# A change to a kernel

A Trainium2 kernel in Tile for eight cores. Each change is traced through the code before it is run; then its result is given, and at the end why.

## The inputs

From the reference program:

~~~python
D_MODEL = 1024
BATCH = 1
SEQ = 512
DEPTH = 2
GRID_W = 64
CTX_LEN = 256
N_MIXERS = 4
NORM_EPS = 1e-6
ROPE_THETA = 10000.0
HEAD_DIM = 64
BLOCK = 128
NEG_INF = -1e30
DIFF_HEADS = D_MODEL // (2 * HEAD_DIM)
DIFF_V_DIM = 2 * HEAD_DIM
DIFF_QK_WIDTH = 2 * DIFF_HEADS * HEAD_DIM
DIFF_V_WIDTH = DIFF_HEADS * DIFF_V_DIM
SHORT_CONV_W = 3
WIN_Q_HEADS = D_MODEL // HEAD_DIM
WIN_KV_HEADS = 4
WIN_GROUP = WIN_Q_HEADS // WIN_KV_HEADS
WINDOW = 128
SPAN = BLOCK + 2 * WINDOW
CONF_CONV_W = 31
D_FF = -(-(8 * D_MODEL) // (3 * 256)) * 256
kernel_name = "hybrid_interleaved_diffusion_block"
_drawn_inputs = setup_float32
def setup_float32(seed: int = 0) -> dict:
    key = jax.random.key(0)
    keys = iter(jax.random.split(key, 48))
    def nrm(shape, std):
        return jax.random.normal(next(keys), shape, jnp.float32) * std
    def gain(shape):
        return 1.0 + nrm(shape, 0.05)
    d = D_MODEL
    n_a, n_b, n_c, n_d = (_n_layers_of(k) for k in range(N_MIXERS))
    return {
        "x": nrm((BATCH, SEQ, d), 1.0),
        "c": nrm((BATCH, d), 1.0),
        "ctx": nrm((BATCH, CTX_LEN, d), 1.0),
        "c_ctx": nrm((d,), 1.0),
        "ada_w": nrm((DEPTH, d, 6 * d), 0.5 * d ** -0.5),
        "ada_b": nrm((DEPTH, 6 * d), 0.02),
        "norm1": gain((DEPTH, d)),
        "norm2": gain((DEPTH, d)),
        "ffn_w_gate_up": nrm((DEPTH, d, 2 * D_FF), d ** -0.5),
        "ffn_w_down": nrm((DEPTH, D_FF, d), D_FF ** -0.5),
        "diff_w_qkv": nrm((n_a, d, 2 * DIFF_QK_WIDTH + DIFF_V_WIDTH), d ** -0.5),
        "diff_w_o": nrm((n_a, DIFF_V_WIDTH, d), DIFF_V_WIDTH ** -0.5),
        "diff_q_norm": gain((n_a, HEAD_DIM)),
        "diff_k_norm": gain((n_a, HEAD_DIM)),
        "diff_lam_q1": nrm((n_a, HEAD_DIM), 0.1),
        "diff_lam_k1": nrm((n_a, HEAD_DIM), 0.1),
        "diff_lam_q2": nrm((n_a, HEAD_DIM), 0.1),
        "diff_lam_k2": nrm((n_a, HEAD_DIM), 0.1),
        "diff_subln": gain((n_a, DIFF_V_DIM)),
        "sc_w_in": nrm((n_b, d, 3 * d), d ** -0.5),
        "sc_conv_w": nrm((n_b, SHORT_CONV_W, d), SHORT_CONV_W ** -0.5),
        "sc_w_out": nrm((n_b, d, d), d ** -0.5),
        "win_w_qkv": nrm((n_c, d, (WIN_Q_HEADS + 2 * WIN_KV_HEADS) * HEAD_DIM), d ** -0.5),
        "win_w_o": nrm((n_c, d, d), d ** -0.5),
        "win_q_norm": gain((n_c, HEAD_DIM)),
        "win_k_norm": gain((n_c, HEAD_DIM)),
        "win_sink": nrm((n_c, WIN_Q_HEADS), 0.5),
        "cf_w_pw1": nrm((n_d, d, 2 * d), d ** -0.5),
        "cf_b_pw1": nrm((n_d, 2 * d), 0.01),
        "cf_dw_w": nrm((n_d, CONF_CONV_W, d), CONF_CONV_W ** -0.5),
        "cf_dw_b": nrm((n_d, d), 0.01),
        "cf_ln_g": gain((n_d, d)),
        "cf_ln_b": nrm((n_d, d), 0.01),
        "cf_w_pw2": nrm((n_d, d, d), d ** -0.5),
        "cf_b_pw2": nrm((n_d, d), 0.01),
    }
def setup_float32(seed=0):
    import zlib
    import numpy as np
    out = dict(_drawn_inputs(seed))
    spreads = {}
    factors = {'diff_q_norm': 8.0,
     'diff_k_norm': 8.0,
     'diff_lam_q1': 200.0,
     'diff_lam_k1': 3.383,
     'diff_lam_q2': 3.51,
     'diff_subln': 4.124,
     'norm2': 3.703}
    for name, (base, spread) in spreads.items():
        noise = np.random.default_rng([zlib.crc32(name.encode()), seed]).standard_normal(out[name].shape)
        drawn = base * np.exp(spread * noise) if base else spread * noise
        out[name] = jnp.asarray(drawn.astype(out[name].dtype))
    for name, factor in factors.items():
        out[name] = (out[name] * factor).astype(out[name].dtype)
    return out
def setup_inputs():
    return {k: jnp.asarray(v).astype(jnp.bfloat16) for k, v in setup_float32(0).items()}
~~~

## The kernel

This version passes the check below. Parts that the changes do not touch are left out, as marked.

~~~python
from contextlib import ExitStack
import math
import numpy as np
import ml_dtypes
import concourse.bass as bass
from concourse import mybir
BF = mybir.dt.bfloat16
F32 = mybir.dt.float32
HF = mybir.dt.float16
ACT = mybir.ActivationFunctionType
ALU = mybir.AluOpType
AX = mybir.AxisListType
ENG = mybir.EngineType
NOSYNC = mybir.DependencyInfo(mybir.DependencyClass.NoSync, mybir.DependencyReason.DATA)
SYNC = mybir.DependencyInfo(mybir.DependencyClass.Sync, mybir.DependencyReason.DATA)
P = 128
NC = 8
GROUPS = [list(range(NC))]
EPS = 1e-6
LAM_INIT = 0.2
TAB_LE = "natural_log_exp_and_others"
TAB_SILU = "silu_and_others"
def input_shard_spec():
    return {"ffn_w_down": (None, ("core_a", "core_b", "hbm"), None)}
# ... lines 25 to 41 left out
def kernel(tc, ins, outs):
    with tc.manual_schedule(engines={ENG.PE, ENG.Activation, ENG.DVE}):
        _body(tc, ins, outs)
def _body(tc, ins, outs):
# ... lines 46 to 56 left out
    def T(shape, dt, name):
        return pools[0].tile(shape, dt, name=name, tag=name)
    def K(shape, dt, name):
        return sb.tile(shape, dt, name=name)
    def after(inst, prev, kind=NOSYNC):
        tc.add_manual_dep(inst.ins, prev.ins.name, kind, reason="order")
    gates = {}
    def gate(name, inst):
        for l in gates.get(name, ()):
            after(l, inst, SYNC)
    queue = []
    def ld(dst, src, win=None, lim=3):
        l = nc.sync.dma_start(out=dst, in_=src)
        if queue:
            after(l, queue[-1])
        if len(queue) >= lim:
            after(l, queue[-lim], SYNC)
        queue.append(l)
        if win:
            gates.setdefault(win, []).append(l)
        return l
    def kp(src):
        return src.rearrange("(k p) c -> p k c", p=P)
    xa = T([P, 6, 1024], BF, "xa")
    own = T([96, 1024], BF, "own")
    cm = K([P, 4, P], BF, "cm")
    ada0 = T([P, 8, 256], BF, "ada0")
    cr = T([16, P], BF, "cr")
    va = T([112, P], BF, "va")
    vb = T([21, P], BF, "vb")
    ct = T([P, 2, 64], F32, "ct")
    wqkv = T([P, 8, 384], BF, "wqkv")
    W = ins["diff_w_qkv"][0]
# ... lines 90 to 98 left out
    nc.scalar.dma_start(out=ct[:], in_=ct_d[:])
    ld(own[0:64], ins["x"][0, bass.ds(pid * 64, 64), :], lim=99)
    ld(own[64:96], ins["ctx"][0, bass.ds(pid * 32, 32), :], lim=99)
    ld(ada0[:], kp(ins["ada_w"][0][:, bass.ds(pid * 256, 256)]), lim=99)
    nc.gpsimd.dma_start(out=va[0:16], in_=ins["norm1"].rearrange("l (k p) -> (l k) p", p=P))
    nc.gpsimd.dma_start(out=va[16:112], in_=ins["ada_b"].rearrange("l (k p) -> (l k) p", p=P))
    nc.gpsimd.dma_start(out=vb[0:16], in_=ins["norm2"].rearrange("l (k p) -> (l k) p", p=P))
    nc.gpsimd.dma_start(out=vb[16:17], in_=ins["diff_subln"][:])
    nc.gpsimd.dma_start(out=vb[17:18].rearrange("o (a c) -> o a c", a=2), in_=ins["diff_q_norm"][0:1, :].unsqueeze(1).broadcast_to([1, 2, 64]))
    nc.gpsimd.dma_start(out=vb[18:19].rearrange("o (a c) -> o a c", a=2), in_=ins["diff_k_norm"][0:1, :].unsqueeze(1).broadcast_to([1, 2, 64]))
    for j, n in enumerate(("diff_lam_q1", "diff_lam_q2", "diff_lam_k1", "diff_lam_k2")):
        nc.gpsimd.dma_start(out=vb[19 + j // 2:20 + j // 2, 64 * (j % 2):64 * (j % 2) + 64], in_=ins[n][0:1, :])
    for i in (2, 3):
        ld(xa[:, i:i + 1, :], xsrc[:, i:i + 1, :], lim=99)
    for i in range(2):
        ld(xa[:, 4 + i:5 + i, :], csrc[:, i:i + 1, :])
    def qk_cols(j):
        for m in range(2):
            c0 = (1 - j) * 128 + 64 * m
            ld(wqkv[:, :, c0:c0 + 64], kp(W[:, bass.ds(pid * 64 + (j * 1024 + m * 512), 64)]), lim=4)
# ... lines 119 to 130 left out
    def load_gu(l, win=None):
        g = wgu[l]
        for j in range(4):
            for q in range(2):
                ld(g[:, 2 * j:2 * j + 2, q * 352:(q + 1) * 352],
                   kp(ins["ffn_w_gate_up"][l][256 * j:256 * j + 256, bass.ds(pid * 352 + q * 2816, 352)]), win)
    def load_d(l, win=None):
        for j in range(3):
            w = 96 if j == 2 else 128
            ld(wd[l][0:w, j, :], ins["ffn_w_down"][l][j * P:j * P + w, :], win)
# ... lines 141 to 157 left out
    load_d(1, "B")
    ident, perm, bones, ones = (cm[:, j, :] for j in range(4))
    epst = K([P, 2], F32, "epst")
    nc.vector.memset(epst[:, 0:1], EPS)
    nc.vector.memset(epst[:, 1:2], -math.log(8.0))
    zz = K([P, 512], BF, "zz")
    nc.vector.memset(zz[:], 0.0)
    wp = [None]
    def warm(n, w=512, pw=None):
        if pw is None:
            pw = wp[0].tile([P, 512], F32, name="pw", tag="bk")
        for _ in range(n):
            nc.tensor.matmul(pw[:, 0:w], lhsT=zz[:, 0:P], rhs=zz[:, 0:w], start=True, stop=True)
    def gather(dst, src, pat="R p f -> S p R f"):
        with tc.collective(replica_groups=GROUPS, shared_outs=[dst], sems=1) as cc:
            (s,) = cc.sems
            inc = cc.remote_dma_broadcast_einops(dst, src, remote_sem=s, repeat=pat)
            cc.wait_inc(s, inc, acquire=[dst])
            return cc.last_trigger
    with tc.psum_pool(name="pa", bufs=4) as pa:
        wp[0] = pa
        def bank(name, dt=F32, shape=None, pool=None):
            return (pool or pa).tile(shape or [P, 512], dt, name=name, tag="bk")
        warm(3)
        cs = T([P, 2, 8, 64], F32, "cs")
        exps = []
        for p0 in (0, 32, 64, 96):
            sl = slice(p0, p0 + 32)
            if p0 % 64 == 0:
                src = ct[sl, :, 0:8].unsqueeze(3).broadcast_to([32, 2, 8, 64])
            else:
                src = ct[sl].unsqueeze(2).broadcast_to([32, 2, 8, 64])
            exps.append((cs[sl], src))
        cos, sin = (cs[:, j].rearrange("p r c -> p (r c)") for j in range(2))
        xT = T([P, 8, 512], BF, "xT")
        xcT = T([P, 8, 256], HF, "xcT")
        mA_s = T([P, 4], F32, "mA_s")
        rw_s = T([3, 96], HF, "rw_s")
        rwg = T([3, 8, 96], HF, "rwg")
        mA = T([P, 8, 4], F32, "mA")
        ew = T([3, P], BF, "ew")
        sel = T([3, 1], BF, "sel")
        e2 = T([96, 3], HF, "e2")
        br = [T([3, P], HF, f"br{j}") for j in range(3)]
        nc.vector.memset(ew[:], 64.0 * EPS)
        nc.vector.memset(ew[0:2], 0.0)
        nc.vector.memset(sel[:], 0.0)
        nc.vector.memset(sel[0:2], 1.0)
        nc.vector.memset(e2[:], 0.0)
        for t in br:
            nc.vector.memset(t[:], 0.0)
        pvc = bank("pvc", BF, [P, 1024])
        nc.tensor.transpose(pvc[:, 0:16], cr[:], ident[0:16, 0:16])
        e16 = T([P, 16], F32, "e16")
        nc.scalar.activation(e16[:], pvc[:, 0:16], ACT.Exp, scale=-1.0)
        nc.vector.tensor_scalar(out=e16[:], in0=e16[:], scalar1=1.0, scalar2=None, op0=ALU.add)
        nc.vector.reciprocal(e16[:], e16[:])
        cT = T([P, 2, 8], HF, "cT")
        nc.vector.tensor_tensor(out=cT[:].rearrange("p a k -> p (a k)"), in0=pvc[:, 0:16], in1=e16[:], op=ALU.mult)
        def flip(i, eng):
            px = bank("px", BF, [P, 8, P])
            for k in range(8):
                nc.tensor.transpose(px[:, k, :], xa[:, i, k * P:(k + 1) * P], ident)
            eng(xT[:, :, i * P:(i + 1) * P], px[:])
        flip(0, nc.vector.tensor_copy)
        flip(1, nc.vector.tensor_copy)
        warm(2)
        ss = T([96, 2], F32, "ss")
        junk = T([96, 1024], BF, "junk")
        nc.scalar.activation(junk[:], own[:], ACT.Square, accum_out=ss[:, 0:1])
        nc.scalar.activation(ss[:, 0:1], ss[:, 0:1], ACT.Ln, bias=epst[0:96, 0:1], scale=1.0 / 1024)
        nc.scalar.activation(e2[0:64, 0:1], ss[0:64, 0:1], ACT.Exp, scale=0.5)
        nc.scalar.activation(e2[64:96, 1:2], ss[64:96, 0:1], ACT.Exp, scale=0.5)
        nc.scalar.activation(e2[:, 2:3], ss[:, 0:1], ACT.Exp, scale=1.0)
        ss = T([96, 2], F32, "ss")
        junk = T([96, 1024], BF, "junk")
        nc.scalar.activation(junk[:], own[:], ACT.Square, accum_out=ss[:, 0:1])
        nc.scalar.activation(ss[:, 0:1], ss[:, 0:1], ACT.Ln, bias=epst[0:96, 0:1], scale=1.0 / 1024)
        nc.scalar.activation(e2[0:64, 0:1], ss[0:64, 0:1], ACT.Exp, scale=0.5)
        nc.scalar.activation(e2[64:96, 1:2], ss[64:96, 0:1], ACT.Exp, scale=0.5)
        nc.scalar.activation(e2[:, 2:3], ss[:, 0:1], ACT.Exp, scale=1.0)
        flip(1, nc.vector.tensor_copy)
        warm(1)
        pv = bank("pv", BF, [P, 1024])
        nc.tensor.transpose(pv[:, 0:112], va[:], ident[0:112, 0:112])
        vaT = K([P, 112], F32, "vaT")
        nc.vector.tensor_copy(vaT[:], pv[:, 0:112])
        n1T, abT = vaT[:, 0:16], vaT[:, 16:112]
        pv2 = bank("pv2", BF, [P, 1024])
        nc.tensor.transpose(pv2[:, 0:21], vb[:], ident[0:21, 0:21])
        vbT = K([P, 21], F32, "vbT")
        nc.vector.tensor_copy(vbT[:], pv2[:, 0:21])
        vcT = K([P, 3], F32, "vcT")
        n2T = vbT[:, 0:16]
        subT, qnT, knT, cwT = vbT[:, 16:17], vbT[:, 17:18], vbT[:, 18:19], vcT[:]
        prow = bank("prow")
        nc.tensor.matmul(prow[0:3, 0:96], lhsT=e2[:], rhs=ident[0:96, 0:96], start=True, stop=True)
        nc.scalar.copy(rw_s[:], prow[0:3, 0:96])
        pm = bank("pm")
        for j in range(2):
            for k in range(8):
                nc.tensor.matmul(pm[:, 2 * j:2 * j + 2], lhsT=ada0[:, k, j * 128:(j + 1) * 128], rhs=cT[:, :, k],
                                 start=(k == 0), stop=(k == 7))
        nc.vector.tensor_copy(mA_s[:], pm[:, 0:4])
        warm(1)
        with tc.collective(replica_groups=GROUPS, shared_outs=[mA[:], rwg[:]], sems=2) as cc:
            for j, (dst, src) in enumerate(((mA, mA_s), (rwg, rw_s))):
                inc = cc.remote_dma_broadcast_einops(dst[:], src[:], remote_sem=cc.sems[j], repeat="R p f -> S p R f")
                cc.wait_inc(cc.sems[j], inc, acquire=[dst[:]])
        for dst, src in exps:
            nc.gpsimd.tensor_copy(dst, src)
        flip(2, nc.scalar.copy)
        flip(3, nc.vector.tensor_copy)
        warm(3)
        mAv = mA[:, :, 0:4].rearrange("p r (j c) -> p r j c", c=2)
        sh1 = T([P, 4, 2, 2], HF, "sh1")
        S1 = T([P, 4, 2, 2], F32, "S1")
        def ab(src):
            return src.rearrange("p (r j) -> p r j", j=2).unsqueeze(3).broadcast_to([P, 4, 2, 2])
        nc.vector.tensor_tensor(out=S1[:], in0=mAv[:, 4:8], in1=ab(abT[:, 8:16]), op=ALU.add)
        nc.vector.scalar_tensor_tensor(out=S1[:], in0=S1[:], scalar=1.0, in1=ab(n1T[:, 0:8]), op0=ALU.add, op1=ALU.mult)
        nc.vector.tensor_tensor(out=sh1[:], in0=mAv[:, 0:4], in1=ab(abT[:, 0:8]), op=ALU.add)
        for h in range(2):
            px = bank("px", BF, [P, 4, 256])
            for k in range(4):
                for i in range(2):
                    nc.tensor.transpose(px[:, k, i * P:(i + 1) * P], xa[:, 4 + i, (4 * h + k) * P:(4 * h + k + 1) * P], ident)
            for k in range(4 * h, 4 * h + 4):
                S = S1[:, k // 2, k % 2, 1:2]
                if h:
                    nc.scalar.activation(xcT[:, k, :], px[:, k % 4, :], ACT.Copy, scale=S)
                else:
                    nc.vector.tensor_scalar(out=xcT[:, k, :], in0=px[:, k % 4, :], scalar1=S, scalar2=None, op0=ALU.mult)
        warm(2)
        Wl = T([P, 8, 384], HF, "Wl")
        def fold(eng, dst, lo, k, c):
            S = S1[:, k // 2, k % 2, c:c + 1]
            if eng is nc.scalar:
                nc.scalar.activation(dst, wqkv[:, k, lo:lo + 128], ACT.Copy, scale=S)
            else:
                eng.tensor_scalar(out=dst, in0=wqkv[:, k, lo:lo + 128], scalar1=S, scalar2=None, op0=ALU.mult)
        kT = T([P, 768], HF, "kT")
        qTs = [T([P, 256], HF, "qTa"), T([P, 256], HF, "qTb")]
        def kstep(pq, w, c0, k, src, n=512, lo=0):
            nc.tensor.matmul(pq[:, 0:n], lhsT=w[:, k, c0:c0 + 128], rhs=src[:, k, lo:lo + n], start=(k == 0), stop=False)
        def rows(lo, hi):
            return rwg[:, lo // 64:hi // 64, 0:64] if lo < 512 else rwg[:, :, 64:96]
        def v3(ap, lo):
            return ap.rearrange("p (r t) -> p r t", t=64 if lo < 512 else 32)
        def shift(pq, j, lo, hi):
            nc.tensor.matmul(v3(pq[:, 0:hi - lo], lo), lhsT=br[j][:], rhs=rows(lo, hi), start=False, stop=True)
        bcs = [T([P, 2], HF, f"bcs{j}") for j in range(3)]
        pbs = {}
        def brow(j):
            pbs[j] = p_ = bank("pbr")
            for k in range(8):
                nc.tensor.matmul(p_[:, 0:2], lhsT=wqkv[:, k, j * 128:(j + 1) * 128], rhs=sh1[:, k // 2, k % 2, :], start=(k == 0), stop=(k == 7))
            nc.scalar.copy(bcs[j][:], p_[:, 0:2])
        def brow2(j):
            nc.tensor.matmul(pbs[j][0:2, 128:256], lhsT=bcs[j][:], rhs=ident, start=True, stop=True)
            nc.scalar.copy(br[j][0:2, :], pbs[j][0:2, 128:256])
        brow(0)
        for k in range(8):
            fold(nc.vector, Wl[:, k, 0:128], 0, k, 0)
        for k in (4, 5):
            fold(nc.scalar, Wl[:, k, 128:256], 128, k, 0)
        pqk = pg.tile([P, 1024], F32, name="pqk", tag="S")
        for k in range(8):
            kstep(pqk, Wl, 0, k, xT)
            if k == 5:
                brow2(0)
        shift(pqk, 0, 0, 512)
        sqk = T([P, 512], BF, "sqk")
        nc.scalar.activation(sqk[:], pqk[:, 0:512], ACT.Square)
        pqc = pg.tile([P, 1024], F32, name="pqc", tag="S")
        brow(1)
        for k in range(8):
            kstep(pqc, wqkv, 0, k, xcT, 256)
            if k == 5:
                brow2(1)
        shift(pqc, 0, 512, 768)
        lam = K([P, 8], F32, "lam")
        lq = T([P, 2], F32, "lq")
        onef = T([P, P], F32, "onef")
        nc.gpsimd.memset(onef[:], 1.0)
        nc.gpsimd.memset(lq[:], 0.0)
        for j in range(2):
            sl = slice(64 * j, 64 * j + 64)
            nc.gpsimd.tensor_tensor(out=lq[sl, j:j + 1], in0=vbT[sl, 19:20], in1=vbT[sl, 20:21], op=ALU.mult)
        nlam, Li, nlL, epsL = lam[:, 2:3], lam[:, 4:5], lam[:, 5:6], lam[:, 6:7]
        g08 = K([P, 1], F32, "g08")
        def lam_ops():
            nc.vector.scalar_tensor_tensor(out=nlam, in0=lam[:, 1:2], scalar=-LAM_INIT, in1=lam[:, 0:1], op0=ALU.add, op1=ALU.subtract)
            nc.vector.scalar_tensor_tensor(out=lam[:, 3:4], in0=nlam, scalar=-1.0, in1=nlam, op0=ALU.mult, op1=ALU.max)
            nc.vector.tensor_scalar(out=lam[:, 3:4], in0=lam[:, 3:4], scalar1=1.0, scalar2=None, op0=ALU.max)
            nc.vector.reciprocal(Li, lam[:, 3:4])
            nc.vector.tensor_tensor(out=nlL, in0=nlam, in1=Li, op=ALU.mult)
            nc.vector.scalar_tensor_tensor(out=epsL, in0=Li, scalar=EPS, in1=Li, op0=ALU.mult, op1=ALU.mult)
            nc.vector.tensor_scalar(out=g08[:], in0=subT, scalar1=1.0 - LAM_INIT, scalar2=None, op0=ALU.mult)
        def head_sq(pq, lo, n, nm):
            sq = T([P, n], BF, "sq" + nm)
            nc.scalar.activation(sq[:], pq[:, lo:lo + n], ACT.Square)
            return sq
        def head_uv(pq, lo, n, gain, nm, tlo=0):
            u = T([P, n], HF, "u" + nm)
            v = T([P, n], HF, "v" + nm)
            for t, tab in ((u, cos), (v, sin)):
                nc.vector.scalar_tensor_tensor(out=t[:], in0=pq[:, lo:lo + n], scalar=gain, in1=tab[:, tlo:tlo + n], op0=ALU.mult, op1=ALU.mult)
            return u, v
        def head_sum(lo, n, nm, sq):
            pss = bank("pss" + nm)
            nc.tensor.matmul(v3(pss[:, 0:n], lo), lhsT=ew[:], rhs=rows(lo, lo + n), start=True, stop=False)
            nc.tensor.matmul(pss[:, 0:n], lhsT=bones, rhs=sq[:], start=False, stop=True)
            return pss
        def head_r(n, nm, pss, bias):
            r = T([P, n], F32, "r" + nm)
            nc.scalar.activation(r[:], pss[:, 0:n], ACT.Ln, scale=1.0 / 64)
            nc.scalar.activation(r[:], r[:], ACT.Exp, scale=-0.5, bias=bias)
            return r
        def head_rope(n, nm, uv):
            pr = bank("pr" + nm)
            nc.tensor.matmul(pr[:, 0:n], lhsT=ident, rhs=uv[0][:], start=True, stop=False)
            nc.tensor.matmul(pr[:, 0:n], lhsT=perm, rhs=uv[1][:], start=False, stop=True)
            return pr
        rt = T([P, 6], F32, "rt")
        rwt = T([3, 768], HF, "rwt")
        nc.gpsimd.tensor_copy(v3(rwt[:, 0:512], 0), rows(0, 512))
        nc.gpsimd.tensor_copy(v3(rwt[:, 512:768], 512), rows(512, 768))
        for k in range(4):
            fold(nc.vector, Wl[:, k, 128:256], 128, k, 0)
        for k in (6, 7):
            fold(nc.gpsimd, Wl[:, k, 128:256], 128, k, 0)
        for k in range(8):
            fold(nc.gpsimd, Wl[:, k, 256:384], 256, k, 0)
        sqc = head_sq(pqc, 0, 256, "c")
        pssk = head_sum(0, 512, "k", sqk)
        pqa = bank("pqa")
        for k in range(8):
            kstep(pqa, Wl, 128, k, xT, 256, 0)
        shift(pqa, 1, 0, 256)
        uvk = head_uv(pqk, 0, 512, knT, "k")
        rk = head_r(512, "k", pssk, 0.0)
        sq0 = head_sq(pqa, 0, 256, "qa")
        uv0 = head_uv(pqa, 0, 256, qnT, "qa")
        pssc = head_sum(512, 256, "c", sqc)
        prk = head_rope(512, "k", uvk)
        pss0 = head_sum(0, 256, "qa", sq0)
        pr0 = head_rope(256, "qa", uv0)
        rc = head_r(256, "c", pssc, 0.0)
        r0_ = head_r(256, "qa", pss0, epst[:, 1:2])
        nc.vector.tensor_tensor(out=kT[:, 0:512], in0=prk[:], in1=rk[:], op=ALU.mult)
        nc.vector.scalar_tensor_tensor(out=kT[:, 512:768], in0=pqc[:, 0:256], scalar=knT, in1=rc[:], op0=ALU.mult, op1=ALU.mult)
        nc.vector.tensor_tensor(out=qTs[0][:], in0=pr0[:, 0:256], in1=r0_[:], op=ALU.mult)
        cTk = K([P, 8], HF, "cTk")
        nc.gpsimd.tensor_copy(cTk[:], cT[:, 0, :])
        mB_s = T([P, 4], F32, "mB_s")
        mB = K([P, 8, 4], F32, "mB")
        spools = [pg, pg]
        scount = [0]
        def stile(nm, dt=F32):
            p_ = spools[scount[0] % 3]
            scount[0] += 1
            return p_.tile([P, 1024 if dt is F32 else 2048], dt, name=nm, tag="S")
        st = {}
        def s_mm(i, m):
            if m == 0:
                st[i] = dict(sm=T([P, 8], F32, f"sm{i}"), dd=T([P, 2, P], BF, f"dd{i}"), e=[], S=[])
            S = stile("S")
            st[i]["S"].append(S)
            for lo, hi in ((0, 512), (512, 768)):
                nc.tensor.matmul(S[:, lo:hi], lhsT=qTs[i // 2][64 * m:64 * m + 64, (i % 2) * P:(i % 2 + 1) * P], rhs=kT[64 * m:64 * m + 64, lo:hi],
                                 start=True, stop=True)
        def s_max(i, m):
            nc.vector.tensor_reduce(out=st[i]["sm"][:, m:m + 1], in_=st[i]["S"][m][:, 0:768], axis=AX.X, op=ALU.max, negate=True)
        def s_exp(i, m):
            sm = st[i]["sm"]
            e = T([P, 768], BF, f"e{i % 2}_{m}")
            nc.scalar.activation(e[:], st[i]["S"][m][:, 0:768], ACT.Exp, bias=sm[:, m:m + 1], scale=1.0, accum_out=sm[:, 2 + m:3 + m])
            st[i]["e"].append(e)
        s_mm(0, 0)
        s_max(0, 0)
        s_exp(0, 0)
        s_mm(0, 1)
        s_max(0, 1)
        s_exp(0, 1)
        pmm = bank("pmm")
        for j in range(4):
            for k in range(8):
                nc.tensor.matmul(pmm[:, 64 * j:64 * j + 64], lhsT=ada1a[:, k, j * 128:(j + 1) * 128],
                                 rhs=cT[:, 0, k:k + 1].broadcast_to([P, 64]), start=(k == 0), stop=(k == 7))
        brow(2)
        pl = bank("pl")
        for i in range(6):
            nc.tensor.matmul(pl[:, 256 + i:257 + i], lhsT=rwt[:, i * P:(i + 1) * P], rhs=sel[:], start=True, stop=True)
        nc.tensor.matmul(pl[:, 264:266], lhsT=onef[:], rhs=lq[:], start=True, stop=True)
        brow2(2)
        nc.scalar.copy(mB_s[:], pmm[:, 0:256].rearrange("p (j o) -> p j o", o=64)[:, :, 0])
        gather(mB[:], mB_s[:])
        nc.scalar.activation(lam[:, 0:2], pl[:, 264:266], ACT.Exp)
        plt = T([P, 6], F32, "plt")
        nc.scalar.copy(plt[:], pl[:, 256:262])
    oTn = K([P, 512], BF, "oTn")
    oall = K([P, 8, 64], BF, "oall")
    mB1 = K([P, 8, 6], F32, "mB1")
    nag0 = [K([P, 8, 2, 64], BF, f"nag0{q}") for q in range(4)]
    nag0r = K([P, 8, 64], F32, "nag0r")
    mod0 = K([P, 4, 8], F32, "mod0")
    S2a = K([P, 8], F32, "S2a")
    sh2a = K([P, 8], HF, "sh2a")
    h0 = K([P, 8, 64], F32, "h0")
    dw = K([P, 3, P], BF, "dw")
    b0 = K([P, 8], F32, "b0")
    mB1_s = K([P, 6], F32, "mB1_s")
    COLS = [(0, 128), (128, 256), (256, 352)]
    GU = [(352 * h + c0, 352 * h + c1) for h in range(2) for c0, c1 in COLS]
    def col_mm(pb_, w, tiles, sh):
        for j, (c0, c1) in enumerate(tiles):
            for k in range(8):
                nc.tensor.matmul(pb_[0:c1 - c0, 64 * j:64 * j + 64], lhsT=w[:, k, c0:c1], rhs=sh[:, k:k + 1].broadcast_to([P, 64]),
                                 start=(k == 0), stop=(k == 7))
    def col_take(pb_, n, b):
        cols = pb_[:, 0:384].rearrange("p (j o) -> p j o", o=64)[:, :, 0]
        if n == 6:
            for lo in (0, 3):
                nc.vector.tensor_copy(b[:, lo:lo + 2], cols[:, lo:lo + 2])
                nc.vector.tensor_copy(b[0:96, lo + 2:lo + 3], cols[0:96, lo + 2:lo + 3])
        else:
            nc.vector.tensor_copy(b[:, 0:n], cols[:, 0:n])
    ro = T([P, 512], F32, "ro")
    osq = T([P, 512], BF, "osq")
    with tc.psum_pool(name="pb", bufs=1, reuse_waits="tile") as pb, tc.psum_pool(name="pb1", bufs=1, reuse_waits="tile") as pb1:
        def scores(i, m):
            s_mm(i, m)
            s_max(i, m)
            s_exp(i, m)
        def weights(i):
            sm = st[i]["sm"]
            nc.vector.reciprocal(sm[:, 4:6], sm[:, 2:4])
            for mm in range(2):
                (nc.gpsimd if mm and i < 3 else nc.vector).tensor_scalar(out=st[i]["dd"][:, mm, :], in0=ident, scalar1=sm[:, 4 + mm:5 + mm],
                                        scalar2=(Li if mm == 0 else nlL), op0=ALU.mult, op1=ALU.mult)
        def combine(i):
            pt = pb1.tile([P, 512], F32, name="pt", tag="pt")
            for kt in range(6):
                d = pt[:, kt * P:(kt + 1) * P] if kt < 4 else py[:, (kt - 4) * P:(kt - 3) * P]
                for m in range(2):
                    nc.tensor.matmul(d, lhsT=st[i]["e"][m][:, kt * P:(kt + 1) * P], rhs=st[i]["dd"][:, m, :],
                                     start=(m == 0), stop=(m == 1))
            st[i]["pt"] = pt
            st[i]["at"] = T([P, 6, P], BF, f"at{i % 2}")
        def evac_a(i):
            nc.scalar.copy(st[i]["at"][:, 0:4, :].rearrange("p k q -> p (k q)"), st[i]["pt"][:])
        def evac_v(i):
            nc.vector.tensor_copy(st[i]["at"][:, 4:6, :].rearrange("p k q -> p (k q)"), py[:, 0:256])
        def values(i):
            for kt in range(6):
                nc.tensor.matmul(py[:, 256 + (i % 2) * P:384 + (i % 2) * P], lhsT=vv[:, kt, :], rhs=st[i]["at"][:, kt, :],
                                 start=(kt == 0), stop=(kt == 5))
        def keep():
            nc.vector.tensor_copy(o01[:], py[:, 256:512])
        def opart(lo):
            return (o01[:] if lo == 0 else py[:, 256:512]), st["pos"][:, 2 * lo:2 * lo + 256]
        def onorm1(lo, hi):
            if lo == 0:
                st["pos"] = stile("pos")
            po, pos = opart(lo)
            nc.scalar.activation(osq[:, lo:hi], po, ACT.Square)
            nc.tensor.matmul(pos, lhsT=ones, rhs=osq[:, lo:hi], start=True, stop=True)
        def onorm2(lo, hi):
            po, pos = opart(lo)
            nc.scalar.activation(ro[:, lo:hi], pos, ACT.Ln, bias=epsL, scale=1.0 / 128)
            nc.scalar.activation(ro[:, lo:hi], ro[:, lo:hi], ACT.Exp, scale=-0.5)
            nc.vector.scalar_tensor_tensor(out=oTn[:, lo:hi], in0=po, scalar=g08[:, 0:1], in1=ro[:, lo:hi], op0=ALU.mult, op1=ALU.mult)
        py = pb1.tile([P, 512], F32, name="py", tag="py")
        o01 = T([P, 256], F32, "o01")
        vv = T([P, 6, P], BF, "vv")
        def vproj(lo, hi):
            for i in range(lo, hi):
                src, o = (xT, 0) if i < 4 else (xcT, 4)
                w = (Wl if i < 4 else wqkv)[:, :, 256:384]
                d = pvv[:, i * P:(i + 1) * P] if i < 4 else py[:, (i - 4) * P:(i - 3) * P]
                for k in range(8):
                    nc.tensor.matmul(d, lhsT=src[:, k, (i - o) * P:(i - o + 1) * P], rhs=w[:, k, :], start=(k == 0), stop=False)
                nc.tensor.matmul(d, lhsT=rwt[:, i * P:(i + 1) * P], rhs=br[2][:], start=False, stop=True)
        spools.append(pb)
        s_mm(1, 0)
        s_max(1, 0)
        s_exp(1, 0)
        pqb = pb1.tile([P, 512], F32, name="pqb", tag="pt")
        for k in range(8):
            kstep(pqb, Wl, 128, k, xT, 256, 256)
        shift(pqb, 1, 256, 512)
        sq1 = head_sq(pqb, 0, 256, "qb")
        uv1 = head_uv(pqb, 0, 256, qnT, "qb", 256)
        nc.vector.reciprocal(rt[:], plt[:, 0:6])
        lam_ops()
        weights(0)
        s_mm(1, 1)
        s_max(1, 1)
        nc.tensor.matmul(v3(py[:, 0:256], 256), lhsT=ew[:], rhs=rows(256, 512), start=True, stop=False)
        nc.tensor.matmul(py[:, 0:256], lhsT=bones, rhs=sq1[:], start=False, stop=True)
        r1 = head_r(256, "qb", py, epst[:, 1:2])
        for h in range(2):
            nc.tensor.matmul(py[:, 256:512], lhsT=ident if h == 0 else perm, rhs=uv1[h][:], start=(h == 0), stop=(h == 1))
        pvv = pb1.tile([P, 512], F32, name="pvv", tag="pt")
        vproj(0, 4)
        nc.vector.tensor_tensor(out=qTs[1][:], in0=py[:, 256:512], in1=r1[:], op=ALU.mult)
        vproj(4, 6)
        for i in range(6):
            src = pvv[:, i * P:(i + 1) * P] if i < 4 else py[:, (i - 4) * P:(i - 3) * P]
            if i > 3:
                nc.scalar.activation(vv[:, i, :], src, ACT.Copy, scale=rt[:, i:i + 1])
            else:
                nc.vector.tensor_scalar(out=vv[:, i, :], in0=src, scalar1=rt[:, i:i + 1], scalar2=None, op0=ALU.mult)
        s_exp(1, 1)
        s_mm(2, 0)
        s_max(2, 0)
        combine(0)
        evac_a(0)
        s_exp(2, 0)
        weights(1)
        evac_v(0)
        s_mm(2, 1)
        s_max(2, 1)
        s_exp(2, 1)
        s_mm(3, 0)
        combine(1)
        evac_a(1)
        s_max(3, 0)
        s_exp(3, 0)
        values(0)
        weights(2)
        evac_v(1)
        s_mm(3, 1)
        s_max(3, 1)
        s_exp(3, 1)
        nc.vector.tensor_tensor(out=mod0[:].rearrange("p b c -> p (b c)"), in0=mB[:].rearrange("p r j -> p (r j)"), in1=abT[:, 16:48], op=ALU.add)
        nc.vector.scalar_tensor_tensor(out=S2a[:], in0=mod0[:, 2, :], scalar=1.0, in1=n2T[:, 0:8], op0=ALU.add, op1=ALU.mult)
        nc.vector.tensor_copy(sh2a[:], mod0[:, 1, :])
        values(1)
        keep()
        combine(2)
        pbm = stile("pbm")
        col_mm(pbm, wgu[0], GU, sh2a)
        evac_v(2)
        evac_a(2)
        weights(3)
        combine(3)
        onorm1(0, 256)
        evac_a(3)
        evac_v(3)
        onorm2(0, 256)
        values(2)
        values(3)
        pxo = stile("pxo", BF)
        for k in range(8):
            nc.tensor.transpose(pxo[:, k * 64:(k + 1) * 64], own[0:64, k * P:(k + 1) * P], ident[0:64, 0:64])
        nc.tensor.transpose(pxo[:, 512:515], vc[:], ident[0:3, 0:3])
        onorm1(256, 512)
        for j in range(6):
            for k in range(8):
                nc.tensor.matmul(pbm[:, 512 + 64 * j:576 + 64 * j], lhsT=ada1b[:, k, j * 128:(j + 1) * 128],
                                 rhs=cTk[:, k:k + 1].broadcast_to([P, 64]), start=(k == 0), stop=(k == 7))
        onorm2(256, 512)
        col_take(pbm, 6, b0)
        nc.vector.tensor_copy(mB1_s[:], pbm[:, 512:896].rearrange("p (j o) -> p j o", o=64)[:, :, 0])
        nc.vector.tensor_copy(h0[:].rearrange("p k t -> p (k t)"), pxo[:, 0:512])
        nc.vector.tensor_copy(vcT[:], pxo[:, 512:515])
        for j in range(3):
            nc.gpsimd.tensor_scalar(out=dw[:, j, :], in0=ident, scalar1=vcT[:, j:j + 1], scalar2=1.0, op0=ALU.mult, op1=ALU.mult)
    sp_cm.__exit__(None, None, None)
    pools[0] = es.enter_context(tc.sbuf_pool(name="sl", bufs=1, reuse_waits="tile"))
# ... lines 630 to 633 left out
    def fb(name, dt=F32, shape=None):
        return pf.tile(shape or [P, 512], dt, name=name, tag="bk")
    PAIRS = [(0, 2), (2, 4), (4, 6), (6, 8)]
    AG = "R p f -> S p R f"
    def send(dst, src, sem, a2a=False):
        kw = dict(rearrange="R p S f -> S p R f") if a2a else dict(repeat=AG)
        return box[0].remote_dma_broadcast_einops(dst, src, remote_sem=sem, **kw)
    def flat(t):
        return t[:].rearrange("p r f t -> p r (f t)")
    class Spread:
        def __init__(self, nm, h, S, dst, rdst, sems):
            self.h, self.S, self.dst, self.rdst, self.sems = h, S, dst, rdst, sems
            self.sq = T([P, 8, 64], BF, "nsq")
            self.a = [T([P, 2, 64], BF, f"na{q}") for q in range(4)]
            self.r = T([P, 64], F32, "nr")
            self.n = 0
        def piece(self, q):
            lo, hi = PAIRS[q]
            nc.vector.tensor_tensor(out=self.a[q][:], in0=self.h[:, lo:hi, :], in1=self.S[:, lo:hi].unsqueeze(2).broadcast_to([P, 2, 64]), op=ALU.mult)
            nc.scalar.activation(self.sq[:, lo:hi, :], self.h[:, lo:hi, :], ACT.Square)
            inc = send(flat(self.dst[q]), self.a[q][:].rearrange("p f t -> p (f t)"), self.sems[q])
            box[0].wait_inc(self.sems[q], inc, acquire=[flat(self.dst[q])])
        def add(self, q):
            if q == 0:
                self.pss = pg.tile([P, 512], F32, name="nss", tag="bk")
            for k in range(*PAIRS[q]):
                nc.tensor.matmul(self.pss[:, 0:64], lhsT=ones, rhs=self.sq[:, k, :], start=(self.n == 0), stop=(self.n == 7))
                self.n += 1
        def close(self):
            nc.scalar.activation(self.r[:], self.pss[:, 0:64], ACT.Ln, bias=epst[:, 0:1], scale=1.0 / 1024)
            nc.scalar.activation(self.r[:], self.r[:], ACT.Exp, scale=-0.5)
            inc = send(self.rdst[:], self.r[:], self.sems[4])
            self.trigger = box[0].last_trigger
            box[0].wait_inc(self.sems[4], inc, acquire=[self.rdst[:]])
            self.rall = self.rdst[:].rearrange("p r t -> p (r t)")
    def out_proj(w, act_in, hin, gate_, hn, sp_):
        for q in range(4):
            py = fb("py", shape=[P, 2, 64])
            for j, f in enumerate(range(*PAIRS[q])):
                for k in range(8):
                    nc.tensor.matmul(py[:, j, :], lhsT=w[:, k, f * P:(f + 1) * P], rhs=act_in[:, k, :], start=(k == 0), stop=(k == 7))
            for j, f in enumerate(range(*PAIRS[q])):
                nc.vector.scalar_tensor_tensor(out=hn[:, f, :], in0=py[:, j, :], scalar=gate_[:, f:f + 1],
                                               in1=hin[:, f, :], op0=ALU.mult, op1=ALU.add)
            sp_.piece(q)
            if q:
                sp_.add(q - 1)
    def col_bias(w, tiles, sh, nm):
        pb_ = fb("pbias")
        col_mm(pb_, w, tiles, sh)
        b = T([P, 8], F32, "bias" + nm)
        col_take(pb_, len(tiles), b)
        return b
    def ffn(l, sp_, bias, g2, rcv, rsems, fin, mid, between):
# ... lines 688 to 690 left out
        def mmu(j, ks):
            c0, c1 = GU[j]
            for k in ks:
                nc.tensor.matmul(pgs[j][0:c1 - c0, :], lhsT=wgu[l][:, k, c0:c1], rhs=sp_.dst[k // 2][:, :, k % 2, :],
                                 start=(k == 0), stop=(k == 7))
# ... lines 696 to 700 left out
        for j in range(3):
# ... lines 702 to 704 left out
            sg = T([P, 512], BF, f"sg{j}")
            nc.scalar.activation(sg[0:w], t[0:w], ACT.Silu, bias=bias[0:w, j:j + 1])
            u = T([P, 512], F32, f"tu{j % 2}")
            nc.vector.tensor_tensor(out=u[0:w], in0=pgs[3 + j][0:w], in1=rall[0:w], op=ALU.mult)
            a = T([P, 512], BF, f"act{j}")
            nc.vector.scalar_tensor_tensor(out=a[0:w], in0=u[0:w], scalar=bias[0:w, 3 + j:4 + j], in1=sg[0:w], op0=ALU.add, op1=ALU.mult)
            act.append((a, w))
        if l == 0:
# ... lines 713 to 715 left out
        def mm(pd, ft, j):
            a, w = act[j]
            nc.tensor.matmul(pd[:], lhsT=wd[l][0:w, j, ft * P:(ft + 1) * P], rhs=a[0:w], start=(j == 0), stop=(j == 2))
        def evac(pd, ft):
            dst = snd[ft // 2][:, :, ft % 2, :]
            src = pd[:].rearrange("p (s t) -> p s t", s=8)
            if ft % 2 == 1:
                nc.scalar.activation(dst, src, ACT.Copy, scale=g2[:, ft:ft + 1])
            else:
                nc.vector.tensor_scalar(out=dst, in0=src, scalar1=g2[:, ft:ft + 1], scalar2=None, op0=ALU.mult)
        def summed(q):
            pr = fb("prs", shape=[P, 2, 64])
            for r in range(8):
                nc.tensor.matmul(pr[:], lhsT=ident, rhs=rcv[q][:, r, :, :], start=(r == 0), stop=(r == 7))
            return pr
        pds = [pg.tile([P, 512], F32, name="pd", tag="bk") for _ in range(2)] + [fb("pd") for _ in range(2)]
# ... lines 732 to 735 left out
        for ft in range(8):
# ... lines 737 to 744 left out
            if ft % 2:
                q = ft // 2
                incs.append(send(flat(rcv[q]), snd[q][:].rearrange("p s f t -> p s (f t)"), rsems[q], True))
                box[0].wait_inc(rsems[q], incs[q], acquire=[flat(rcv[q])])
            if ft == 6:
# ... lines 750 to 754 left out
    def fresh(pool, nm):
        return ([pool([P, 8, 2, 64], BF, f"{nm}{q}") for q in range(4)], pool([P, 8, 64], F32, f"{nm}r"))
# ... lines 757 to 761 left out
    with tc.collective(replica_groups=GROUPS, shared_outs=[oall[:], mB1[:], nag0r[:]] + [flat(t) for t in nag0], sems=7) as cc:
        box[0] = cc
        inc = send(oall[:], oTn[:].rearrange("p (s t) -> p s t", s=8), cc.sems[0], True)
        cc.wait_inc(cc.sems[0], inc, acquire=[oall[:]])
        gate("O", cc.last_trigger)
# ... lines 767 to 772 left out
        gate("A", sp0.trigger)
    nc.vector.tensor_tensor(out=mod1[:].rearrange("p b c -> p (b c)"), in0=mB1[:].rearrange("p r j -> p (r j)"), in1=abT[:, 48:96], op=ALU.add)
    nc.vector.scalar_tensor_tensor(out=S1b[:], in0=mod1[:, 1, :], scalar=1.0, in1=n1T[:, 8:16], op0=ALU.add, op1=ALU.mult)
    nc.vector.scalar_tensor_tensor(out=S2b[:], in0=mod1[:, 4, :], scalar=1.0, in1=n2T[:, 8:16], op0=ALU.add, op1=ALU.mult)
    for j, src in enumerate((0, 3)):
        nc.vector.tensor_copy(shb[:, j, :], mod1[:, src, :])
# ... lines 779 to 787 left out
    with tc.collective(replica_groups=GROUPS, shared_outs=outs_, sems=23) as cc:
# ... lines 789 to 792 left out
        def mid0():
            bcv.append(col_bias(win, [(0, 128), (128, 256), (256, 384)], shb[:, 0, :], "c"))
        def fin0(q, pr):
            lo, hi = PAIRS[q]
            nc.vector.tensor_tensor(out=h2[:, lo:hi, :], in0=pr[:], in1=h1[:, lo:hi, :], op=ALU.add)
            sp1.piece(q)
            if q:
                sp1.add(q - 1)
        pcv = []
        def mmc(j, ks):
            for k in ks:
                nc.tensor.matmul(pcv[j][:], lhsT=win[:, k, j * P:(j + 1) * P], rhs=nag1[k // 2][:, :, k % 2, :], start=(k == 0), stop=(k == 7))
        def between0(q):
            if q == 3:
                pcv.extend(fb(f"pcv{j}") for j in range(3))
                for j in (1, 2, 0):
                    mmc(j, range(0, 2))
# ... lines 810 to 821 left out
        csb = T([P, 512], F32, "csb")
        nc.scalar.activation(csb[:], tcv[:], ACT.Identity, bias=bcv[:, 1:2])
        tuv = T([P, 512], F32, "tuv")
        nc.vector.tensor_tensor(out=tuv[:], in0=pcv[2][:], in1=rall, op=ALU.mult)
# ... lines 826 to 832 left out
        for hf in range(2):
# ... lines 834 to 837 left out
            nc.vector.scalar_tensor_tensor(out=gg[:, c], in0=tb[:, c], scalar=bcv[:, 0:1], in1=pcc[:, 0:256], op0=ALU.add, op1=ALU.mult)
        inc = send(gall[:], gg[:].rearrange("p (s t) -> p s t", s=8), sm_[9], True)
        cc.wait_inc(sm_[9], inc, acquire=[gall[:]])
        b1 = col_bias(wgu[1], GU, shb[:, 1, :], "1")
        sp2 = Spread("2", h3, S2b, nag2, nag2r, sm_[10:15])
        out_proj(wout, gall, h2, mod1[:, 2, :], h3, sp2)
        warm(2)
        sp2.add(3)
        sp2.close()
# ... lines 847 to 849 left out
        def out_piece(q):
            pot = fb("pot", BF, [P, 1024])
            for k in range(*PAIRS[q]):
                nc.tensor.transpose(pot[0:64, (k % 2) * P:(k % 2 + 1) * P], hb[:, k, :], ident)
            (nc.vector.tensor_copy if q % 2 else nc.scalar.copy)(obs[q][:], pot[0:64, 0:256])
            oinc.append(send(oas[q][:], obs[q][:], sm_[19 + q]))
        def fin1(q, pr):
            lo, hi = PAIRS[q]
            nc.vector.tensor_tensor(out=hb[:, lo:hi, :], in0=pr[:], in1=h3[:, lo:hi, :], op=ALU.add)
            if q:
                out_piece(q)
        def between1(q):
            if q == 1:
                out_piece(0)
# ... lines 864 to 870 left out
~~~

## The check

Each version is built for the chip and then run in the instruction-level simulator with its race detector on. The run must end, and the outputs must be finite and agree with the reference within bounds. A version can fail by a data race, a semaphore race, a deadlock, NaN or inf, wrong values, a read of memory that it has not written, or a refusal by the build. The simulator fills memory that was never written with NaN and refuses most reads of bytes that still belong to an earlier tile. Tile gives a tile its slot at its first write; tiles of one tag take their slots in the order in which the code first writes them, while other ready work may be reordered; a deadlock over slots is found when the kernel is built. The race detector takes semaphore waits and drains, with what follows from them, as order. Queue order serves between TensorE's matmuls and transposes, except in the row-tile case below; on another engine it does not order a compute instruction's write after an earlier compute instruction's read, whatever the distance. It also counts as data races, when nothing orders them, two engines on one PSUM bank and 32-partition quadrant, reads included; two matmuls from different row tiles of one tiling mode into one bank and quadrant; and two Pool instructions in which different Q7 cores both read or both write the same 16 partitions, the cores being counted from each operand's start partition. A wait on an engine's compute instruction covers its earlier compute instructions. Most reads of SBUF or PSUM bytes last written under another tensor's name are refused, padding included.

## Change 1, to the kernel above

~~~diff
--- before.py
+++ after.py
@@ -229,27 +229,6 @@
         nc.scalar.activation(e2[0:64, 0:1], ss[0:64, 0:1], ACT.Exp, scale=0.5)
         nc.scalar.activation(e2[64:96, 1:2], ss[64:96, 0:1], ACT.Exp, scale=0.5)
         nc.scalar.activation(e2[:, 2:3], ss[:, 0:1], ACT.Exp, scale=1.0)
-        ss = T([96, 2], F32, "ss")
-        junk = T([96, 1024], BF, "junk")
-        nc.scalar.activation(junk[:], own[:], ACT.Square, accum_out=ss[:, 0:1])
-        nc.scalar.activation(ss[:, 0:1], ss[:, 0:1], ACT.Ln, bias=epst[0:96, 0:1], scale=1.0 / 1024)
-        nc.scalar.activation(e2[0:64, 0:1], ss[0:64, 0:1], ACT.Exp, scale=0.5)
-        nc.scalar.activation(e2[64:96, 1:2], ss[64:96, 0:1], ACT.Exp, scale=0.5)
-        nc.scalar.activation(e2[:, 2:3], ss[:, 0:1], ACT.Exp, scale=1.0)
-        flip(1, nc.vector.tensor_copy)
-        warm(1)
-        pv = bank("pv", BF, [P, 1024])
-        nc.tensor.transpose(pv[:, 0:112], va[:], ident[0:112, 0:112])
-        vaT = K([P, 112], F32, "vaT")
-        nc.vector.tensor_copy(vaT[:], pv[:, 0:112])
-        n1T, abT = vaT[:, 0:16], vaT[:, 16:112]
-        pv2 = bank("pv2", BF, [P, 1024])
-        nc.tensor.transpose(pv2[:, 0:21], vb[:], ident[0:21, 0:21])
-        vbT = K([P, 21], F32, "vbT")
-        nc.vector.tensor_copy(vbT[:], pv2[:, 0:21])
-        vcT = K([P, 3], F32, "vcT")
-        n2T = vbT[:, 0:16]
-        subT, qnT, knT, cwT = vbT[:, 16:17], vbT[:, 17:18], vbT[:, 18:19], vcT[:]
         prow = bank("prow")
         nc.tensor.matmul(prow[0:3, 0:96], lhsT=e2[:], rhs=ident[0:96, 0:96], start=True, stop=True)
         nc.scalar.copy(rw_s[:], prow[0:3, 0:96])
@@ -264,6 +243,18 @@
             for j, (dst, src) in enumerate(((mA, mA_s), (rwg, rw_s))):
                 inc = cc.remote_dma_broadcast_einops(dst[:], src[:], remote_sem=cc.sems[j], repeat="R p f -> S p R f")
                 cc.wait_inc(cc.sems[j], inc, acquire=[dst[:]])
+        pv = bank("pv", BF, [P, 1024])
+        nc.tensor.transpose(pv[:, 0:112], va[:], ident[0:112, 0:112])
+        vaT = K([P, 112], F32, "vaT")
+        nc.vector.tensor_copy(vaT[:], pv[:, 0:112])
+        n1T, abT = vaT[:, 0:16], vaT[:, 16:112]
+        pv2 = bank("pv2", BF, [P, 1024])
+        nc.tensor.transpose(pv2[:, 0:21], vb[:], ident[0:21, 0:21])
+        vbT = K([P, 21], F32, "vbT")
+        nc.vector.tensor_copy(vbT[:], pv2[:, 0:21])
+        vcT = K([P, 3], F32, "vcT")
+        n2T = vbT[:, 0:16]
+        subT, qnT, knT, cwT = vbT[:, 16:17], vbT[:, 17:18], vbT[:, 18:19], vcT[:]
         for dst, src in exps:
             nc.gpsimd.tensor_copy(dst, src)
         flip(2, nc.scalar.copy)
@@ -336,6 +327,7 @@
             if k == 5:
                 brow2(1)
         shift(pqc, 0, 512, 768)
+        brow(2)
         lam = K([P, 8], F32, "lam")
         lq = T([P, 2], F32, "lq")
         onef = T([P, P], F32, "onef")
@@ -395,6 +387,7 @@
         for k in range(8):
             kstep(pqa, Wl, 128, k, xT, 256, 0)
         shift(pqa, 1, 0, 256)
+        brow2(2)
         uvk = head_uv(pqk, 0, 512, knT, "k")
         rk = head_r(512, "k", pssk, 0.0)
         sq0 = head_sq(pqa, 0, 256, "qa")
@@ -431,31 +424,28 @@
             nc.vector.tensor_reduce(out=st[i]["sm"][:, m:m + 1], in_=st[i]["S"][m][:, 0:768], axis=AX.X, op=ALU.max, negate=True)
         def s_exp(i, m):
             sm = st[i]["sm"]
-            e = T([P, 768], BF, f"e{i % 2}_{m}")
+            e = T([P, 768], BF, f"e{i % 3}_{m}")
             nc.scalar.activation(e[:], st[i]["S"][m][:, 0:768], ACT.Exp, bias=sm[:, m:m + 1], scale=1.0, accum_out=sm[:, 2 + m:3 + m])
             st[i]["e"].append(e)
-        s_mm(0, 0)
-        s_max(0, 0)
-        s_exp(0, 0)
-        s_mm(0, 1)
-        s_max(0, 1)
-        s_exp(0, 1)
+        pl = bank("pl")
+        for i in range(6):
+            nc.tensor.matmul(pl[:, 256 + i:257 + i], lhsT=rwt[:, i * P:(i + 1) * P], rhs=sel[:], start=True, stop=True)
+        nc.tensor.matmul(pl[:, 264:266], lhsT=onef[:], rhs=lq[:], start=True, stop=True)
+        nc.scalar.activation(lam[:, 0:2], pl[:, 264:266], ACT.Exp)
+        nc.vector.reciprocal(rt[:], pl[:, 256:262])
         pmm = bank("pmm")
         for j in range(4):
             for k in range(8):
                 nc.tensor.matmul(pmm[:, 64 * j:64 * j + 64], lhsT=ada1a[:, k, j * 128:(j + 1) * 128],
                                  rhs=cT[:, 0, k:k + 1].broadcast_to([P, 64]), start=(k == 0), stop=(k == 7))
-        brow(2)
-        pl = bank("pl")
-        for i in range(6):
-            nc.tensor.matmul(pl[:, 256 + i:257 + i], lhsT=rwt[:, i * P:(i + 1) * P], rhs=sel[:], start=True, stop=True)
-        nc.tensor.matmul(pl[:, 264:266], lhsT=onef[:], rhs=lq[:], start=True, stop=True)
-        brow2(2)
+        s_mm(0, 0)
+        s_max(0, 0)
+        s_mm(0, 1)
+        s_max(0, 1)
+        s_exp(0, 0)
         nc.scalar.copy(mB_s[:], pmm[:, 0:256].rearrange("p (j o) -> p j o", o=64)[:, :, 0])
         gather(mB[:], mB_s[:])
-        nc.scalar.activation(lam[:, 0:2], pl[:, 264:266], ACT.Exp)
-        plt = T([P, 6], F32, "plt")
-        nc.scalar.copy(plt[:], pl[:, 256:262])
+        s_exp(0, 1)
     oTn = K([P, 512], BF, "oTn")
     oall = K([P, 8, 64], BF, "oall")
     mB1 = K([P, 8, 6], F32, "mB1")
@@ -542,17 +532,15 @@
         spools.append(pb)
         s_mm(1, 0)
         s_max(1, 0)
-        s_exp(1, 0)
         pqb = pb1.tile([P, 512], F32, name="pqb", tag="pt")
         for k in range(8):
             kstep(pqb, Wl, 128, k, xT, 256, 256)
         shift(pqb, 1, 256, 512)
         sq1 = head_sq(pqb, 0, 256, "qb")
+        s_exp(1, 0)
         uv1 = head_uv(pqb, 0, 256, qnT, "qb", 256)
-        nc.vector.reciprocal(rt[:], plt[:, 0:6])
+        s_mm(1, 1)
         lam_ops()
-        weights(0)
-        s_mm(1, 1)
         s_max(1, 1)
         nc.tensor.matmul(v3(py[:, 0:256], 256), lhsT=ew[:], rhs=rows(256, 512), start=True, stop=False)
         nc.tensor.matmul(py[:, 0:256], lhsT=bones, rhs=sq1[:], start=False, stop=True)
@@ -560,21 +548,22 @@
         for h in range(2):
             nc.tensor.matmul(py[:, 256:512], lhsT=ident if h == 0 else perm, rhs=uv1[h][:], start=(h == 0), stop=(h == 1))
         pvv = pb1.tile([P, 512], F32, name="pvv", tag="pt")
-        vproj(0, 4)
+        vproj(0, 3)
         nc.vector.tensor_tensor(out=qTs[1][:], in0=py[:, 256:512], in1=r1[:], op=ALU.mult)
-        vproj(4, 6)
+        weights(0)
+        s_exp(1, 1)
+        s_mm(2, 0)
+        s_max(2, 0)
+        vproj(3, 6)
+        s_exp(2, 0)
         for i in range(6):
             src = pvv[:, i * P:(i + 1) * P] if i < 4 else py[:, (i - 4) * P:(i - 3) * P]
             if i > 3:
                 nc.scalar.activation(vv[:, i, :], src, ACT.Copy, scale=rt[:, i:i + 1])
             else:
                 nc.vector.tensor_scalar(out=vv[:, i, :], in0=src, scalar1=rt[:, i:i + 1], scalar2=None, op0=ALU.mult)
-        s_exp(1, 1)
-        s_mm(2, 0)
-        s_max(2, 0)
         combine(0)
         evac_a(0)
-        s_exp(2, 0)
         weights(1)
         evac_v(0)
         s_mm(2, 1)
~~~

### Trace

1. The diff, hunk by hunk.
 - Hunk 1 drops the second `ss`/`junk` block, a repeated `flip(1, ...)` and one `warm(1)`. It also takes out the `pv`/`pv2` block.
 - Hunk 2 puts `pv`, `vaT`, `pv2`, `vbT`, `vcT` and their aliases back after the first collective (pool `pa`, tag "bk").
 - Hunk 3 puts `brow(2)` after `shift(pqc, ...)`: a "bk" tile, `bcs[2]`.
 - Hunk 4 puts `brow2(2)` after `shift(pqa, ...)`: `br[2]`.
 - Hunk 5 changes the tags to `e{i % 3}_{m}`. `pl` goes first, then `pmm`, then both scores of i=0. `plt` goes, and `nc.vector.reciprocal(rt[:], pl[:, 256:262])` reads PSUM.
 - Hunk 6 moves `s_exp(1, 0)` after `sq1` and `s_mm(1, 1)` ahead of `lam_ops()`; it drops the `plt` reciprocal and the early `weights(0)`.
 - Hunk 7 splits `vproj` into (0,3) and (3,6), puts `weights(0)` after the `qTs[1]` multiply, and pulls `s_exp(1, 1)`, `s_mm(2, 0)`, `s_max(2, 0)` and `s_exp(2, 0)` ahead of the `vv` evacuation.

2. Hunk 1, removed block. Is `e2` still complete? `nc.vector.memset(e2[:], 0.0)` fills it; the remaining block writes column 0 on rows 0-63, column 1 on rows 64-95 and column 2 on all 96. The matmul `lhsT=e2[:]` follows. The removed copy repeated the same values from `own`. The removed `flip(1)` rewrote `xT[:, :, 128:256]` with the same data; the earlier `flip(1, ...)` stays. Closed.

3. Hunk 2, moved names. Does anything read `n1T`, `abT`, `vbT` or `qnT` before the new place? Between old and new place stand `prow`, `rw_s`, `pm`, `mA_s`, `warm(1)` and the collective, which read `e2`, `ada0`, `cT`. The first reader is `ab(abT[:, 8:16])` in S1, later. `vcT` is written near the end from `pxo`. `lq` on Pool reads `vbT` later than S1. Every read follows its write under the same name.

4. Slots of "bk" in the first part, four, if they go in turn: pw=0, pvc=1, px=2, px=3, pw=0, prow=1, pm=2, pw=3, pv=0, pv2=1, px(flip 2)=2, px(flip 3)=3. `prow` needs `pvc` free, i.e. the `cT` multiply on DVE, written earlier. `pm` needs the first flip's copy. `pv2` needs `nc.scalar.copy(rw_s[:], ...)`. flip(2) needs the `mA_s` copy. Each releasing instruction is earlier in its queue than anything depending on the newcomer. No cycle.

5. Hunks 3 and 4. Tiles from here, again if in turn: pbr0, pbr1, pbr2=a, pssk=b, pqa=c, pssc=d, prk=a, pss0=b, pr0=c, pl=d, pmm=a.
 ACT order: bcs1, br1, bcs2, sqc, br2, rk, sq0, rc, r0_. PE order: pqc, pbr2, pssk, pqa, brow2(2), pssc, prk, pss0, pr0. br2 waits for PE past pqa; pqa waits for `Wl` folds on DVE and Pool, which need only `wqkv` and `S1`. pssc needs sqc, earlier on ACT. pss0 needs pssk's read by `rk` and needs sq0, both possible. No ring.
 Operands of `brow(2)`: `wqkv[:, k, 256:384]` and `sh1`, the former also read by the Pool folds; DMA waits come from Tile. `bcs[2]` is written before `brow2(2)` reads it. In the pbr2 bank, PE's write at 128:256 needs `bcs[2]`, hence ACT's read of 0:2 is done.

6. Hunk 5, `pl`. Six matmuls fill columns 256-261 and one fills 264-265, all start=True. The Trainium skill's PSUM page says such a start clears bits, not data, so earlier columns survive. `rwt`, `sel`, `onef` and `lq` are all written earlier.
 Does the new DVE read collide? `nc.scalar.activation(lam[:, 0:2], pl[:, 264:266], ACT.Exp)` and `nc.vector.reciprocal(rt[:], pl[:, 256:262])` touch one bank in all four quadrants on two engines, and the PSUM page counts read against read as a collision. They are accesses to one tensor, though, and Tile serializes any same-bank pair of two engines within a tensor. ACT first, then DVE with a wait. The DVE operand is one PSUM input with fp32 output to SBUF: legal. Closed by that bank dependency.
 The DVE reciprocal waits on PE `pl`, which waits for pssc's release (rc's Ln) and Pool's `rwt`/`lq`; none waits on later DVE work. pmm needs prk free: the `kT[:, 0:512]` multiply stands before the reciprocal on DVE.

7. Scores of i=0. S00 and S01 take the two `pg` places after pqk and pqc (two tiles of two banks each, as four `pa` banks leave room for). pqk's last reads are sqk and uvk, pqc's the `kT[:, 512:768]` write; all earlier. Both score groups are adjacent on PE, with row tiles 0-63 and 64-127: could they race? They write different tiles, hence different banks. ACT: s_exp(0,0), mB_s copy, s_exp(0,1); the mB_s copy needs pmm, which PE issued before S00. The gather's source is written before it.

8. Slots of "S" by `scount`: s_mm(1,0)=2 goes to pb; s_mm(1,1)=3 to pg, needs s_exp(0,0); s_mm(2,0)=4 to pg, needs s_exp(0,1); s_mm(2,1)=5 to pb, needs s_exp(1,0); s_mm(3,0)=6 needs s_exp(1,1); s_mm(3,1)=7 needs s_exp(2,0); pbm=8 on pb needs s_exp(2,1). All those exps sit earlier in the code than the matmul needing them. pb's first use needs `pa` banks free: the latest readers are the `rt` reciprocal and the mB_s copy, both ahead.

9. Queues through hunks 6 and 7.
 PE: S10, pqb, S11, py sum, py rope, vproj 0-2, S20, vproj 3-5, combine(0).
 ACT: s_exp(0,1), sq1, s_exp(1,0), r1, s_exp(1,1), s_exp(2,0), vv 4-5, evac_a(0).
 DVE: s_max(1,0), uv1, lam_ops, s_max(1,1), qTs[1], weights(0), s_max(2,0), vv 0-3, weights(1), evac_v(0).
 Possible ring at S20? It needs qTs[1] (DVE), which needs py rope (PE earlier) and r1 (ACT, behind s_exp(1,0), whose max is done). s_exp(2,0) needs s_max(2,0), behind weights(0), which needs sm[:, 2:4] from s_exp(0,*) and `Li` from lam_ops. vv 4-5 needs vproj 3-5 behind S20 on PE. Acyclic.

10. Split `vproj`. Tiles 0-2 go to pvv at 0:384, tile 3 at 384:512, tiles 4-5 to py at 0:256. Each group opens and closes inside one trip, so the S20 matmuls between fall in no open group, and in other banks. py 0:256 is overwritten after r1 read it and after qTs[1] read 256:512; Tile tracks both. `br[2]` is complete since `brow2(2)`. `rt` is written in hunk 5, before `vv` reads it.

11. `e` tags: i=0 e0, i=1 e1, i=2 e2, i=3 e0 again. s_exp(2,0) now precedes combine(0), which reads e0; the third pair of tags keeps them apart. Under modulo 2 this would have been a ring. s_exp(3,0) reuses e0_0 after combine(0), issued well before on PE. Growth is 2 x 1536 = 3072 bytes minus `plt`; the total cannot be formed because allocations are left out.

12. `weights(0)`: Pool writes `dd[:, 1, :]`, DVE `dd[:, 0, :]`, both before combine(0). `nlL` and `Li` are written in lam_ops before it. No other reader of `plt` is printed.

13. Weighing. No queue ring, missing writer or wrong-value path turned up. The riskiest new access is DVE's read of `pl` beside ACT's, closed by Tile's same-bank ordering within a tensor; next is the early s_exp(2,0), closed by `e{i % 3}_{m}`. What remains is the unseen SBUF total. The forecast is a pass.

Verdict before the run: it passes the check (chance of passing: 88 in 100).

### Result

The version passed the check.

## Why change 1 passed

A near version deadlocked:

~~~text
concourse.bass_interp.DeadlockException: Deadlock detected!
Tile e0_0_732 (needed by I-733, InstActivation from kernel.py::428) is waiting for a slot of tag 'e0_0' (without tag= or offset=, a tile's tag is its name) of pool 'sp' (bufs=1); all of that tag's slots are held by e0_0_587.
If the tiles on a line above must be live at the same time, raise bufs= for their tag or give some of them another tag.
Core 0, ins I-182, InstDMACopy from kernel.py::69 deadlocked waiting for instruction I-1009, InstRemoteDMABroadcastHostgenTriggerAnt from kernel.py::629 to complete in instruction I-182
[cut]
~~~

From that version to this one:

~~~diff
--- before.py
+++ after.py
@@ -425,5 +425,5 @@
         def s_exp(i, m):
             sm = st[i]["sm"]
-            e = T([P, 768], BF, f"e{i % 2}_{m}")
+            e = T([P, 768], BF, f"e{i % 3}_{m}")
             nc.scalar.activation(e[:], st[i]["S"][m][:, 0:768], ACT.Exp, bias=sm[:, m:m + 1], scale=1.0, accum_out=sm[:, 2 + m:3 + m])
             st[i]["e"].append(e)
~~~

The place most likely to break is the early `s_exp(2, 0)` in hunk 7. It now stands ahead of `combine(0)` in the code, and ahead of the `vv` copies for tiles 4 and 5 on ScalarE. `combine(0)` still reads `st[0]["e"]`.

With `f"e{i % 2}_{m}"`, i=2 asks for tag `e0_0`, which i=0 still holds. The near version's message says exactly this: `e0_0_732` waits for a slot of `e0_0` in pool `sp` (bufs=1), held by `e0_0_587`.

The message does not name the rest of the ring; the code makes it likely. The slot is freed only after the last read in `combine(0)`. Its kt 4 and 5 matmuls write `py[:, 0:256]`, which must wait for `nc.scalar.activation(vv[:, i, :], src, ACT.Copy, ...)` to read the same columns. Under the manual schedule those copies sit behind `s_exp(2, 0)` on ScalarE. The I-182 line looks like a consequence.

`f"e{i % 3}_{m}"` gives i=2 the tags `e2_0` and `e2_1`, so no wait arises. The next reuse of `e0_0` is i=3, whose `s_exp(3, 0)` follows `combine(0)` and `combine(1)`. The deciding rule, from the message and the check: tiles of one tag share `bufs` slots, and when all of that tag's slots are held the next first write waits. The kernel before the change kept two tags for each `m` safely because the `vv` copies and `combine(0)` preceded `s_exp(2, 0)`.

On a chip. No chip run of this version is shown, and a pass in the simulator leaves that open.

The trace in hindsight. The forecast was right. Step 11 decided it: it found that `s_exp(2,0)` now precedes `combine(0)` and that modulo 2 "would have been a ring". It did not write out that ring, which closes through `py[:, 0:256]` and the ScalarE `vv` copies.

One false detail is in step 5, "`Wl` folds on DVE and Pool": columns 128 to 255 for k = 4 and 5 are folded on ScalarE, earlier in its queue, so the conclusion stands.

Step 7's two `pg` places and step 8's slot cycle rest on pool lines left out. The pass settles for this simulator the `pl` bank, the unseen SBUF total and those slots; the near message confirms the `e` tag doubt.

To carry over. When a write to a tagged tile is moved ahead of the last reader of that tag's earlier tile, check whether that reader waits for work queued behind the write on its engine; with one slot per tag, and if that order is kept under the manual schedule, it then needs another tag or, as the message says, a larger `bufs=`.
